# A change to a kernel

A Trainium2 kernel in raw Bass. Each change is traced through the code before it is run; then its result is given, and at the end why.

## The inputs

From the reference program:

~~~python
D_MODEL = 1024
BATCH = 1
SEQ = 256
DEPTH = 2
GRID_W = 64
CTX_LEN = 256
N_DIFF_HEADS = 6
DIFF_HEAD_DIM = 64
DIFF_V_DIM = 2 * DIFF_HEAD_DIM
N_FOURIER_GROUPS = 4
FOURIER_GROUP_DIM = 64
ATTN_QK_W = N_DIFF_HEADS * 2 * DIFF_HEAD_DIM
ATTN_V_W = N_DIFF_HEADS * DIFF_V_DIM
FOURIER_W = N_FOURIER_GROUPS * FOURIER_GROUP_DIM
EVEN_IN_W = 2 * ATTN_QK_W + ATTN_V_W + FOURIER_W
EVEN_MIX_W = ATTN_V_W + FOURIER_W
CONV_K = 3
N_EXPERTS = 16
EC_CAPACITY_FACTOR = 2
D_EXPERT = 1024
ROPE_BASE = 10000.0
Q_BLOCK = 128
EPS = 1e-6
N_EVEN = (DEPTH + 1) // 2
N_ODD = DEPTH // 2
DEPTH_2 = 1
N_MEM = 256
MIX_WIDTH = D_MODEL
M_HEADS = 4
M_WIDTH = MIX_WIDTH // 2
M_DV = M_WIDTH // M_HEADS
M_DK = M_DV // 2
CONV_K_2 = 4
CHUNK = 64
F_BIAS_LO = 3.0
F_BIAS_HI = 6.0
A_HEADS = 4
A_DV = 128
A_WIDTH = A_HEADS * A_DV
Q_LORA = 256
KV_LORA = 128
NOPE_DIM = 128
ROPE_DIM = 64
A_QK = NOPE_DIM + ROPE_DIM
ROPE_THETA = 10000.0
IN_COLS = sum(IN_SPLITS)
X_HEADS = 4
X_HD = 128
def setup_inputs(seed=0):
    out = dict(first_inputs(seed))
    for name, value in second_inputs(seed + 1).items():
        if name != "x":
            out[name + "_2"] = value
    return out
def setup_inputs(seed=0):
    import zlib
    import numpy as np
    out = dict(_drawn_inputs(seed))
    spreads = {}
    factors = {'norm_mix': 3.496,
     'norm_ffn': 4.217,
     'attn_q_norm': 8.0,
     'attn_k_norm': 8.0,
     'lam_k1': 4.058,
     'lam_q2': 4.459,
     'lam_k2': 6.682,
     'attn_subln': 5.81,
     'norm_mix_g_2': 2.934,
     'conv_b_2': 5.713,
     'b_igate_2': 197.112,
     'm_out_g_2': 29.011,
     'cq_norm_g_2': 7.738,
     'ckv_norm_g_2': 4.293,
     'qk_norm_q_2': 6.693,
     'qk_norm_k_2': 7.789,
     'a_out_g_2': 18.761,
     'norm_x_g_2': 8.0,
     'norm_mem_g_2': 8.0,
     'xq_norm_g_2': 8.0,
     'xk_norm_g_2': 8.0,
     'norm_ffn_g_2': 13.04}
    for name, (base, spread) in spreads.items():
        noise = np.random.default_rng([zlib.crc32(name.encode()), seed]).standard_normal(out[name].shape)
        drawn = base * np.exp(spread * noise) if base else spread * noise
        out[name] = __import__('jax').numpy.asarray(drawn.astype(out[name].dtype))
    for name, factor in factors.items():
        out[name] = (out[name] * factor).astype(out[name].dtype)
    return out
~~~

## The kernel

This version passes the check below. Parts that the changes do not touch are left out, as marked.

~~~python
from contextlib import ExitStack
import numpy as np
import concourse.bass as bass
from concourse import mybir
ALU = mybir.AluOpType
ACT = mybir.ActivationFunctionType
AX = mybir.AxisListType.X
F32 = mybir.dt.float32
F32R = mybir.dt.float32r
I32 = mybir.dt.int32
P = 128
D = 1024
SEQ = 256
TT = SEQ // P
KD = D // P
EPS = 1e-6
NEXP = 16
CAP = 2 * SEQ // NEXP
UNIT = 2048
SLOTS = 12
# ... lines 21 to 24 left out
TABLE = {}
# ... lines 26 to 29 left out
    TABLE[_name] = (_at, _n)
    _at += _n
TABLE_COLS = _at
ROWS = {}
# ... lines 34 to 42 left out
def constant_table():
    t = np.zeros((P, TABLE_COLS), np.float32)
    def put(name, a):
        at, n = TABLE[name]
# ... lines 47 to 70 left out
    pick = np.zeros((P, 4, P))
    for h in range(4):
        pick[h, h] = 1.0
    put("pick", pick.reshape(P, 512))
    pick = np.zeros((P, 4, P))
# ... lines 76 to 79 left out
class Signal:
    def __init__(self, sem):
        self.sem, self.given, self.taken = sem, 0, {}
    def give(self, ins):
        self.given += 1
        ins.then_inc(self.sem, 1)
        return self.given
    def take(self, eng, n=1):
        self.taken[eng.engine] = self.taken.get(eng.engine, 0) + n
        eng.wait_ge(self.sem, self.taken[eng.engine])
FF_ORDER = [("ff1", 0)]
for _u in range(1, 16):
    FF_ORDER += [("ff1", _u), ("ff2", _u - 1)]
# ... lines 93 to 102 stand in the diff
        for u in range(n):
            src = a[first + 256 * u:first + 256 * u + 256, :].rearrange("(a p) n -> p a n", p=P)
# ... lines 105 to 155 left out
def build(nc, w, out):
    ctx = ExitStack()
    with ctx:
        def sb(name, shape, dt=F32):
            return ctx.enter_context(nc.sbuf_tensor(name, shape, dt))
        def sem(name):
            return ctx.enter_context(nc.semaphore(name))
        with nc.sbuf_tensor("ring_split", [P, SLOTS, UNIT], F32R) as ring_split:
            pass
        ring = sb("ring", [P, SLOTS, UNIT])
        with nc.sbuf_tensor("table_split", [P, TABLE_COLS + 3072], F32R) as table_split:
            pass
        table = sb("table", [P, TABLE_COLS + 3072])
        x = sb("x", [P, TT, D])
        xn = sb("xn", [P, TT, D])
        with nc.sbuf_tensor("hT_split", [P, KD, SEQ], F32R) as hT_split:
            pass
        hT = sb("hT", [P, KD, SEQ])
# ... lines 174 to 186 left out
        with nc.sbuf_tensor("scratch_split", [P, 13824], F32R) as scratch_split:
            pass
        scratch = sb("scratch", [P, 13824])
        def carve(base, kb, *shape, parts=P):
            n = int(np.prod(shape))
            at = int(kb * 256)
            v = base[0:parts, at:at + n]
            if len(shape) == 1:
                return v
            names = "abcd"[:len(shape)]
            return v.rearrange(f"p ({' '.join(names)}) -> p {' '.join(names)}",
                               **{c: s for c, s in zip(names, shape)})
        S = scratch[:, :]
        XN = xn[:, :, :].rearrange("p t d -> p (t d)")
# ... lines 201 to 203 left out
        def tab(name, *shape):
            at, n = TABLE[name]
# ... lines 206 to 211 left out
        ident = tab("ident")
# ... lines 213 to 216 left out
        mask_q, mask_k = tab("mask_q", TT, SEQ), tab("mask_k", TT, SEQ)
        pick, pick_ada = tab("pick", 4, P), tab("pick_ada", 4, P)
# ... lines 219 to 226 left out
        def vcol(name, k=0, n=1):
            at = ROWS[name][0] + k
# ... lines 229 to 256 left out
        table_tile = carve(TB, TABLE["mask_q"][0] / 256.0, UNIT)
# ... lines 258 to 277 left out
        hm, oa = carve(S, 0, TT, 512), carve(S, 4, TT, 512)
# ... lines 279 to 285 left out
        kxT, qx = carve(S, 32, 4, SEQ), carve(S, 36, TT, 512)
        qxT, ox, oxT = carve(S, 40, 4, SEQ), carve(S, 48, TT, 512), carve(S, 44, 4, SEQ)
# ... lines 288 to 293 left out
        banks = [ctx.enter_context(nc.psum_tensor(f"bank{b}", [P, 512], F32)) for b in range(8)]
        landed = [sem(f"landed{s}") for s in range(SLOTS)]
        extra_landed = [sem(f"extra_landed{i}") for i in range(EXTRA)]
        unit_read = sem("unit_read")
        full = [sem(f"full{b}") for b in range(8)]
        free = [sem(f"free{b}") for b in range(8)]
        loads = {n: sem(f"load_{n}") for n in ("table", "ident", "x", "ctx", "rows", "cond", "ada", "ada0.1", "ada0.2", "trig", "late", "ada1.0", "ada1.1", "ada1.2", "small", "mem", "qk_maps", "mask")}
        stored = sem("stored")
        v_step, s_step, p_step = Signal(sem("v_step")), Signal(sem("s_step")), Signal(sem("p_step"))
        signals = {}
        def sig(name):
            if name not in signals:
                signals[name] = Signal(sem(name))
            return signals[name]
        place, turns, nxt, ada_open = {}, [0] * 8, [0], [True]
        def tile(pe, name, bank=None):
            if bank is None:
                if nxt[0] % 8 == 7 and ada_open[0]:
                    nxt[0] += 1
                bank = nxt[0] % 8
                nxt[0] += 1
            if turns[bank]:
                pe.wait_ge(free[bank], turns[bank])
            turns[bank] += 1
            assert name not in place, name
            place[name] = (bank, turns[bank])
            return banks[bank]
        def done(name, ins):
            ins.then_inc(full[place[name][0]], 1)
        def product(eng, name):
            b, n = place[name]
            eng.wait_ge(full[b], n)
            return banks[b]
        def copied(eng, name):
            b, n = place[name]
            eng.wait_ge(free[b], n)
# ... lines 330 to 334 left out
        seat, n_unit = {}, 0
# ... lines 336 to 360 left out
        def seating(g):
            return seats[g]
        spare = [ring[:, (base[2] + i) % SLOTS, :] for i in range(SLOTS - TAIL)]
        mem_raw, mem_n, memT = carve(spare[0], 0, TT, D), carve(spare[1], 0, TT, D), carve(spare[2], 0, KD, SEQ)
        kx, vx = carve(spare[3], 0, TT, 512), carve(spare[3], 4, TT, 512)
        part2 = carve(S, 39, TT, D)
# ... lines 367 to 385 stand in the diff
        decay, pmT = carve(spare[0], 0, 4, 2, SEQ), carve(spare[1], 0, 4, 2, SEQ)
        w_parts = [[[ring_split[:, (base[1 + p] + at + i) % SLOTS, :] for i in (a, a + 1)] for a in (0, 2)]
                   for p, at in enumerate((TAIL, 0))]
# ... lines 389 to 395 left out
        release = {}
        def whole(tile_):
            return tile_[:, 0:D], tile_[:, D:2 * D]
        def expert_unit(l, e, s):
# ... lines 400 to 404 left out
            q, filled = seats[seat[f"moe{l}"] + i][:2]
            return whole(ring[:, q, :]), landed[q], e * 16 + 16 * (filled - (1 if i >= TURN and not isinstance(e, int) else 0))
        def slot(pe, key, *shape):
            q, filled, _ = seating(seat[key])
            pe.wait_ge(landed[q], 16 * filled)
            a, b = shape
            return ring[:, q, 0:a * b].rearrange("p (a b) -> p a b", a=a)
# ... lines 412 to 416 left out
        def unit_done_with(key, name):
            b, n = place[name]
            release[seat[key]] = (full[b], n)
        block = ctx.enter_context(nc.Block())
        squares_given = {}
        MOE_READ = sem("moe_read")
        gathered, rows_copied, rows_turned = sem("gathered"), sem("rows_copied"), sem("rows_turned")
        xs_scaled, picked = sem("xs_scaled"), sem("picked")
        xs_ready, rep_ready = sem("xs_ready"), sem("rep_ready")
        rep_turned, comb_ready = sem("rep_turned"), sem("comb_ready")
        silu_ready, act_ready = sem("silu_ready"), sem("act_ready")
        act_turned, actT_ready = sem("act_turned"), sem("actT_ready")
        y_ready, combined = sem("y_ready"), sem("combined")
# ... lines 430 to 445 left out
        def pe_natural(pe, key, name, lhs, kk, width, last=True, ks=None, need=None, bank=None):
            ks = ks or range(kk)
            W = slot(pe, key, kk, width)
            T = tile(pe, name, bank=bank)
            for t in range(TT):
                for k in ks:
                    if need and t == 0 and k % 2 == 0:
                        copied(pe, f"{need}.{(k - ks[0]) // 2}")
                    mm = nc.tensor.matmul(T[:, t * 256:t * 256 + width], lhs[:, k, t * P:(t + 1) * P],
                                          W[:, k, :], start=(k == ks[0]), stop=(k == ks[-1]))
            done(name, mm)
            if last:
                unit_done_with(key, name)
# ... lines 459 to 477 left out
        def pe_in0(pe, u, name, h, parts=None):
            T, hi, lo = tile(pe, name), in0_hi[u % 2], in0_lo(u)
# ... lines 480 to 491 left out
            in0_read[u] = (full[place[name][0]], place[name][1])
            release[seat[("in0", u)]] = in0_read[u]
# ... lines 494 to 500 stand in the diff
            hi, lo = late_hi(n), late_unit(n, ring_split)
            whole_bank = len(ts) == TT
            for i, (ht, wt) in enumerate(((h[0], hi), (h[0], lo), (h[1], hi))):
                for k2 in range(0, kk, 2):
                    if rows and i != 1:
                        sig(rows[i // 2]).take(pe)
                    for t in ts:
                        for k in (k2, k2 + 1):
                            mm = nc.tensor.matmul(T[:, t * 256:t * 256 + 256], ht[:, k, t * P:(t + 1) * P], wt[:, k, :],
                                                  start=(i + k == 0 and t == ts[0]), stop=(i == 2 and k == kk - 1),
                                                  skip_group_check=True)
            if TT - 1 in ts:
                done(name, mm)
                late_read[n] = (full[place[name][0]], place[name][1])
                release[seat[key]] = late_read[n]
        def pe_turned(pe, key, name, rhs, kk, need=None):
            W = slot(pe, key, kk, 256)
# ... lines 518 to 526 left out
        def pe_ada(pe, l, ch, u):
# ... lines 528 to 531 left out
            W = slot(pe, (f"ada{l}.{ch}", u), 2, D)
# ... lines 533 to 551 left out
        def pe_gate(pe, l, ch, at=(None, None)):
# ... lines 553 to 558 left out
        def pe_attend(pe, name, n_it, keys, score, value, beside=None):
# ... lines 560 to 588 left out
        def pe_split_unit(pe, p, n):
            sig("w_split").take(pe)
            release[seat[SPLIT_ORDER[p][n]]] = (sig("w_split").sem, sig("w_split").taken[pe.engine])
            return [z[n % 2].rearrange("p (k n) -> p k n", k=KD) for z in w_parts[p]]
        def pe_split_first(pe, p, name, h, bank):
            T = tile(pe, name, bank=bank)
            hi, lo = (z[0].rearrange("p (k n) -> p k n", k=KD) for z in w_parts[p])
# ... lines 596 to 613 left out
        def pe_turned_split(pe, p, n, name, h, bank=None):
# ... lines 615 to 617 left out
            hi, lo = pe_split_unit(pe, p, n)
# ... lines 619 to 627 left out
        def pe_natural_split(pe, p, n, name, h, bank=None):
            hi, lo = pe_split_unit(pe, p, n)
# ... lines 630 to 664 left out
        def pe_moe(pe, l):
# ... lines 666 to 700 left out
            def expert(e):
# ... lines 702 to 714 left out
                for m in range(2):
                    for k in range(KD):
                        if k % 2 == 0:
                            W, there_sem, count = expert_unit(l, e, 4 * m + k // 2)
# ... lines 719 to 736 left out
                for j in range(4):
                    W, there_sem, count = expert_unit(l, e, 8 + j)
# ... lines 739 to 770 left out
        def _(pe):
            pe.wait_ge(loads["ident"], 16)
# ... lines 773 to 809 left out
            def fourier(part):
                if part < 2:
                    copied(pe, "in0.9")
                    pe.wait_ge(loads["table"], 16)
# ... lines 814 to 893 left out
            pe_router_turn(pe, 0, 3)
# ... lines 895 to 903 stand in the diff
                                          start=True, stop=True)
                done(f"n1.{b}", mm)
            for n, (part, u) in enumerate(CONV_ORDER):
# ... lines 907 to 951 left out
            pe.wait_ge(loads["mask"], 32)
# ... lines 953 to 978 left out
            W = slot(pe, ("ukv", 0), 1, D)
# ... lines 980 to 999 left out
            W = slot(pe, ("uq", 0), 2, 768)
# ... lines 1001 to 1015 left out
            for u in (4, 5):
# ... lines 1017 to 1023 stand in the diff
                for g in range(2):
# ... lines 1025 to 1029 left out
            for g in range(2):
                T = tile(pe, f"qrT{g}")
                for n in range(4):
                    h, t = 2 * g + n // 2, n % 2
                    mm = nc.tensor.transpose(T[0:64, n * P:(n + 1) * P], qa[:, t, h * 192 + P:(h + 1) * 192], ident)
                done(f"qrT{g}", mm)
            T = tile(pe, "krT")
# ... lines 1037 to 1043 stand in the diff
                copied(pe, n)
# ... lines 1045 to 1055 stand in the diff
                nc.tensor.matmul(T[:, 0:n], qaT[:, h, t * P:(t + 1) * P], kaT[:, h, 0:n], start=True, stop=False)
                return nc.tensor.matmul(T[:, 0:n], qrT[:, h, t * P:(t + 1) * P], krT[:, 0:n],
                                        start=False, stop=True)
# ... lines 1059 to 1069 stand in the diff
                if u >= 1:
                    sig("x_ready").take(pe)
                    pe_turn_part(pe, "n3", u - 1)
# ... lines 1073 to 1079 stand in the diff
            for n in ("kxT.0", "kxT.1", "qxT.0", "qxT.1"):
                copied(pe, n)
# ... lines 1082 to 1084 left out
                      lambda i, b: vx[:, b, (i // 2) * P:(i // 2 + 1) * P])
            for i in range(8):
# ... lines 1087 to 1093 stand in the diff
            sig("x_ready").take(pe)
            pe_turn_part(pe, "n4", 3)
            acc = [tile(pe, f"ff2.{i}", bank=4 + i) for i in range(4)]
            for n, (name, u) in enumerate(FF_ORDER):
                if name == "ff1":
                    pe_turned_split(pe, 1, n, f"ff1.{u}", (h_hi, h_lo), bank=u % 4)
                else:
                    sig("w_split").take(pe)
                    release[seat[(name, u)]] = (sig("w_split").sem, sig("w_split").taken[pe.engine])
                    hi, lo = (z[n % 2].rearrange("p (a n) -> p a n", a=2) for z in w_parts[1])
# ... lines 1104 to 1117 left out
        ss = stat(12)
# ... lines 1119 to 1133 left out
        ATT = {"b": (lambda i: i % 2 + 1, oa), "c": (lambda i: 2, ox)}
# ... lines 1135 to 1140 left out
        def plain(name, k0=0):
            return lambda k: (vcol(name, k - k0), None)
        @block.vector
        def _(v):
            V = nc.vector
            def step(ins):
                v_step.give(ins)
                v.wait_ge(v_step.sem, v_step.given)
            def give(name, ins):
                sig(name).give(ins)
                v.wait_ge(sig(name).sem, sig(name).given)
# ... lines 1152 to 1172 left out
            def turned(name, dst, mod, tiles, k0=0):
                for b in tiles:
                    T = product(v, f"{name}.{b}")
                    for i in range(2):
                        k = k0 + 2 * b + i
                        g, s = mod(k)
                        ins = V.tensor_scalar(dst[:, k, :], T[:, i * SEQ:(i + 1) * SEQ], g, s, ALU.mult,
                                              *(() if s is None else (ALU.add,)))
                    empty(v, f"{name}.{b}", ins)
            def group_norm(src, n, width, sq, stats, at):
                step(V.tensor_tensor(sq, src, src, ALU.mult))
                step(V.tensor_reduce(stats[:, at:at + n], sq, AX, ALU.add))
# ... lines 1185 to 1225 left out
            def residual(name, n, gated, last, part=None, between=None, beside=None):
# ... lines 1227 to 1230 left out
                if gated is not None and part is not None:
                    for u in range(n):
                        copied(v, f"{part[1]}.{u}")
                        buf, xs_ = (z[:, :, u * 256:(u + 1) * 256] for z in (part[0], x))
# ... lines 1235 to 1239 left out
                for u in range(n):
                    xs_ = x[:, :, u * 256:(u + 1) * 256]
                    if part is not None:
                        buf, parts = part
                        copied(v, f"{parts}.{u}")
                        buf = buf[:, :, u * 256:(u + 1) * 256]
# ... lines 1246 to 1272 left out
                give("mean_ready", V.tensor_scalar(ss[:, 0:2], ss[:, 0:2], 1.0 / D, EPS, ALU.mult, ALU.add))
# ... lines 1274 to 1301 left out
                def take(e, n):
                    rank = bc(tab("rank").unsqueeze(1), [P, n, CAP])
                    for t in range(TT):
                        ins = V.tensor_tensor(take_p[:, t, e:e + n, :],
                                              bc(order_n[:, t, e:e + n].unsqueeze(2), [P, n, CAP]), rank, ALU.is_equal)
                        step(ins)
                    own = take_p[:, :, e:e + n, :].rearrange("p t e c -> p t (e c)")
                    return V.tensor_tensor(own, own, bc(row_scale.unsqueeze(2), [P, 2, n * CAP]), ALU.mult)
# ... lines 1310 to 1375 left out
            def rest_of_weights(p, n):
                q, filled, _ = seating(seat[SPLIT_ORDER[p][n]])
                hi, lo = w_parts[p]
                v.wait_ge(landed[q], 16 * filled)
                sig("w_hi").take(v)
                give("w_split", V.tensor_tensor(lo[n % 2], ring[:, q, :], hi[n % 2], ALU.subtract))
# ... lines 1382 to 1433 left out
            nm, es = (z.rearrange("p (b m) -> p b m", b=2) for z in (nmax, esum))
# ... lines 1435 to 1556 left out
            v.wait_ge(loads["mem"], 16)
# ... lines 1558 to 1560 left out
            for u in range(2):
# ... lines 1562 to 1564 left out
                for k in (2 * u, 2 * u + 1):
                    step(V.tensor_scalar(ucT[:, k, :], u_pad[:, k, 0:SEQ], vcol("conv_w_2", k), None, ALU.mult))
                    for i in (1, 2, 3):
                        ins = V.scalar_tensor_tensor(out=ucT[:, k, :], in0=u_pad[:, k, i:i + SEQ],
                                                     scalar=vcol("conv_w_2", 4 * i + k), in1=ucT[:, k, :],
                                                     op0=ALU.mult, op1=ALU.add)
# ... lines 1571 to 1576 stand in the diff
                    sig(given).take(v)
                    for k in (2 * b, 2 * b + 1):
                        ins = V.scalar_tensor_tensor(out=lo[:, k, :], in0=T[:, k % 2 * SEQ:(k % 2 + 1) * SEQ],
                                                     scalar=mod(k)[0], in1=hi[:, k, :], op0=ALU.mult, op1=ALU.subtract)
                        if k % 2 == 0:
                            step(ins)
# ... lines 1583 to 1589 stand in the diff
                T = product(v, f"in2.{u}")[:, :].rearrange("p (t h n) -> p t h n", t=2, h=2)
                for t in range(TT):
# ... lines 1592 to 1607 left out
            sq2 = carve(XN, 4, 1024)
# ... lines 1609 to 1645 left out
            v.wait_ge(loads["mask"], 32)
# ... lines 1647 to 1677 left out
            for h in range(4):
                for t in range(TT):
# ... lines 1680 to 1692 stand in the diff
                    b3 = buf[:, t, :].rearrange("p (h d) -> p h d", d=P)
                    ins = V.tensor_tensor(b3, b3, bc(ss[:, 4 * t:4 * t + 4].unsqueeze(2), [P, 4, P]), ALU.mult)
                return ins
# ... lines 1696 to 1723 left out
            step(norm4(hm, sq2, keys_turned))
# ... lines 1725 to 1730 stand in the diff
                    n = keys(i) * P
                    T = product(v, f"{name}s{i}")[:, 0:n]
                    if name == "b":
                        empty(v, f"{name}s{i}", V.tensor_tensor(att_sc[:, i % 2, 0:n], T, mask_q[:, i % 2, 0:n], ALU.add))
# ... lines 1735 to 1748 left out
                for i in range(11):
# ... lines 1750 to 1755 left out
                    beside[name](i)
# ... lines 1757 to 1776 stand in the diff
            for u in range(2):
                T = product(v, f"qx.{u}")[:, :].rearrange("p (t n) -> p t n", t=2)
                own = qx[:, :, u * 256:u * 256 + 256]
                empty(v, f"qx.{u}", V.tensor_tensor(own, T, bc(rs3.unsqueeze(2), [P, 2, 256]), ALU.mult))
                sq = sqx[:, 0:512].rearrange("p (t n) -> p t n", t=2)
# ... lines 1782 to 1787 stand in the diff
            step(V.reciprocal(qn, qn))
            attend("c")
            for b in range(2):
                T = product(v, f"oxT.{b}")
                sig("ox_hi").take(v)
                empty(v, f"oxT.{b}", V.tensor_tensor(ox_lo[:, 2 * b:2 * b + 2, :].rearrange("p k s -> p (k s)"), T[:, :],
# ... lines 1794 to 1799 stand in the diff
                    sig("h4_hi").take(v)
                    for i in range(2):
                        k = 2 * b + i
                        ins = V.scalar_tensor_tensor(out=h_lo[:, k, :], in0=T[:, i * SEQ:(i + 1) * SEQ],
                                                     scalar=vcol("norm_ffn_g_2", k), in1=h_hi[:, k, :],
                                                     op0=ALU.mult, op1=ALU.subtract)
                        if i == 0:
                            step(ins)
# ... lines 1808 to 1815 stand in the diff
            step(V.tensor_scalar(rs4, rs4, 1.0 / D, EPS, ALU.mult, ALU.add))
            step(V.reciprocal(rs4, rs4))
            for n, (name, u) in enumerate(FF_ORDER):
# ... lines 1819 to 1836 left out
        def _(s):
            A = nc.scalar
            def step(ins):
                s_step.give(ins)
                s.wait_ge(s_step.sem, s_step.given)
# ... lines 1842 to 1879 left out
            def turned(name, dst, mod, tiles, k0=0):
                for b in tiles:
                    T = product(s, f"{name}.{b}")
                    for i in range(2):
                        k = k0 + 2 * b + i
                        g, sh = mod(k)
                        src = T[:, i * SEQ:(i + 1) * SEQ]
                        if sh is None:
                            ins = A.activation(dst[:, k, :], src, ACT.Copy, scale=g)
                        else:
                            ins = A.activation(dst[:, k, :], src, ACT.Identity, bias=sh, scale=g)
                    empty(s, f"{name}.{b}", ins)
# ... lines 1892 to 1895 left out
            def moe(l):
# ... lines 1897 to 1900 left out
                for b in range(4):
                    bank, n = place[f"moe_acc{l}.{b}"]
                    s.wait_ge(free[bank], n - 1)
                    A.activation(banks[bank][:, :], table[:, 0:512], ACT.Copy, scale=0.0).then_inc(full[bank], 1)
# ... lines 1905 to 1908 left out
                def expert(e):
                    first = isinstance(e, int) and l == 0
                    s.wait_ge(gathered, e + (e0 + 1))
                    A.copy(xg_s, banks[2][:, 0:256]).then_inc(rows_copied, 1)
# ... lines 1913 to 1915 left out
                    A.activation(silu_s, banks[0][:, 0:256], ACT.Silu).then_inc(silu_ready, 1)
                    s.wait_ge(act_turned, e + (e0 + 1))
                    A.copy(actT.rearrange("p b c -> p (b c)"), banks[1][:, 0:256]).then_inc(actT_ready, 1)
# ... lines 1919 to 1921 left out
            def round_weights(p, n):
                if n >= 2:
                    s.wait_ge(*unit_parts_read[p][n - 2])
                q, filled, _ = seating(seat[SPLIT_ORDER[p][n]])
                s.wait_ge(landed[q], 16 * filled)
# ... lines 1927 to 1929 left out
            s.dma_start(ident, w["constants"][:, 0:P]).then_inc(loads["ident"], 16)
# ... lines 1931 to 1939 left out
            def rounded_rows(name, h, hi):
                for i in range(2):
                    half = slice(4 * i, 4 * i + 4)
# ... lines 1943 to 1945 left out
            def round_in0(u):
                if u >= 2:
                    s.wait_ge(*in0_read[u - 2])
                q, filled, _ = seating(seat[("in0", u)])
# ... lines 1950 to 1958 left out
            s.dma_start(table[:, early], w["constants"][:, early]).then_inc(loads["trig"], 16)
# ... lines 1960 to 1971 left out
            for u in range(3, 6):
# ... lines 1973 to 1980 left out
                else:
                    s.dma_start(table[:, rest], w["constants"][:, rest]).then_inc(loads["table"], 16)
# ... lines 1983 to 2001 left out
            nm, es = (z.rearrange("p (b m) -> p b m", b=2) for z in (nmax, esum))
# ... lines 2003 to 2039 left out
            s.wait_ge(MOE_READ, 12 * NEXP)
# ... lines 2041 to 2082 left out
            s.wait_ge(loads["mem"], 16)
            s.wait_ge(MOE_READ, 12 * (2 * NEXP - 1) + 2)
# ... lines 2085 to 2087 left out
            def convolved(k):
                sig("conv_ready").take(s)
# ... lines 2090 to 2095 stand in the diff
                    for k in (2 * b, 2 * b + 1):
                        ins = A.activation(hi[:, k, :], T[:, k % 2 * SEQ:(k % 2 + 1) * SEQ], ACT.Copy, scale=mod(k)[0])
                    sig(given).give(ins)
            def round_late(n):
                key = LATE[n][0]
                for m in LATE_BEHIND[n]:
# ... lines 2102 to 2109 stand in the diff
            sig("absf_ready").take(s)
            step(A.activation(g_rows2[:, 1, :], g_rows2[:, 0, :], ACT.Exp, scale=-1.0))
# ... lines 2112 to 2127 left out
            for k in (2, 3):
                T = product(s, f"ukv.{k}")
                empty(s, f"ukv.{k}", A.copy(kv[:, 1, (k - 2) * 512:(k - 1) * 512], T[:, :]))
# ... lines 2131 to 2140 stand in the diff
                T = product(s, f"in2.{u}")[:, :].rearrange("p (t n) -> p t n", t=2)
                for t in range(TT):
# ... lines 2143 to 2153 left out
            roots(ss, 8)
            for g in range(2):
# ... lines 2156 to 2162 stand in the diff
                keys, _ = ATT[name]
                for i in range(9):
# ... lines 2165 to 2177 left out
                    if i >= 1:
# ... lines 2179 to 2182 left out
                        empty(s, f"{name}p{j}", A.copy(att_eT[:, j % 2, 0:n], T[:, 0:n]))
# ... lines 2184 to 2208 stand in the diff
                if i >= 2:
                    rounded("n3", "h3_hi", h3_hi, plain("norm_x_g_2"), (i - 2,))
                sig("x_ready").take(s)
# ... lines 2212 to 2229 stand in the diff
                for i in range(2):
# ... lines 2231 to 2251 left out
        def _(g):
            for name, a in ROW_SOURCES(w).items():
                at, n = ROWS[name]
                g.dma_start(vec_rows[at:at + n, :], a).then_inc(loads["rows"], 16)
            g.dma_start(ffn_rows, w["norm_ffn"].rearrange("l (u q) -> (l u) q", q=SEQ)).then_inc(loads["rows"], 16)
            g.wait_ge(landed[seats[7][0]], 16)
# ... lines 2258 to 2281 left out
            for c in (1, 2):
                p_step.give(nc.gpsimd.memset(ada_rows[1][c], 0.0))
                g.wait_ge(p_step.sem, p_step.given)
                load_ada_bias(g, 1, c, loads[f"ada1.{c}"])
            product(g, "gate0.2.1")
# ... lines 2287 to 2298 stand in the diff
                before = seating(g)[2]
                if AHEAD <= g < TAIL:
                    sp.wait_ge(landed[seats[g - AHEAD][0]], 16)
                if before is not None:
                    sp.wait_ge(*release[before])
            def load_expert(l, e, s):
# ... lines 2305 to 2307 left out
                dst, there_sem, _ = expert_unit(l, e, s)
                if dst is two_halves:
                    for a in range(2):
                        sp.dma_start(dst[a], rows[a::2, :]).then_inc(there_sem, 16)
                    return
                tile_ = extra[l][s] if isinstance(e, int) and e == 1 and s < EXTRA else \
                    ring[:, seats[seat[f"moe{l}"] + (s if isinstance(e, int) and e == 0 else (s + TURN) % SLOTS)][0], :]
                sp.dma_start(tile_, rows.rearrange("(p a) n -> p (a n)", a=2)).then_inc(there_sem, 16)
            for item in units:
# ... lines 2317 to 2321 left out
                if item in ("moe0", "moe1"):
                    l = int(item[-1])
                    g0, e0 = seat[item], NEXP * l
# ... lines 2325 to 2327 left out
                    for s in range(SLOTS + 1):
                        for i in turn_of.get(s, ()):
                            if left[i] == "squares":
                                sp.wait_ge(sig("squares_ready").sem, squares_given[l])
# ... lines 2332 to 2337 left out
                        if l == 0 and s < SLOTS - TAIL:
                            sp.wait_ge(*in0_read[9 if s < 3 else 8])
                        if l == 1 and s >= TAIL:
                            sp.wait_ge(*unit_parts_read[0][len(CONV_ORDER) - 1])
                        load_expert(l, 0, s)
                    for s in range(EXTRA, SLOTS):
                        sp.wait_ge(MOE_READ, 12 * e0 + s - EXTRA + 1)
                        load_expert(l, 1, s)
                    for s in range(SLOTS):
                        sp.wait_ge(MOE_READ, 12 * e0 + (TURN + s + 1 if s < EXTRA else 13 + s))
                        load_expert(l, 2, s)
                    with sp.Fori(3, NEXP) as e:
                        for s in range(SLOTS):
                            sp.wait_ge(MOE_READ, e * 12 + (12 * (e0 - 1) + s + 1))
                            load_expert(l, e, s)
# ... lines 2353 to 2364 stand in the diff
                room(g)
# ... lines 2366 to 2371 stand in the diff
                sp.dma_start(out[0, t * P:(t + 1) * P, cols], x[:, t, cols]).then_inc(stored, 16)
            sp.wait_ge(stored, 64)
# ... lines 2374 to 2385 left out
EXTRA = 10
# ... lines 2387 to 2416 left out
~~~

## The check

Each version is built for the chip and then run in the instruction-level simulator with its race detector on. The run must end, and the outputs must be finite and agree with the reference within bounds. A version can fail by a data race, a semaphore race, a deadlock, NaN or inf, wrong values, a read of memory that it has not written, or a refusal by the build. The simulator fills memory that was never written with NaN and refuses most reads of bytes that still belong to an earlier tile. The race detector takes semaphore waits and drains, with what follows from them, as order. Queue order serves between TensorE's matmuls and transposes, except in the row-tile case below; on another engine it does not order a compute instruction's write after an earlier compute instruction's read, whatever the distance. It also counts as data races, when nothing orders them, two engines on one PSUM bank and 32-partition quadrant, reads included; two matmuls from different row tiles of one tiling mode into one bank and quadrant; and two Pool instructions in which different Q7 cores both read or both write the same 16 partitions, the cores being counted from each operand's start partition. A wait on an engine's compute instruction covers its earlier compute instructions. Most reads of SBUF or PSUM bytes last written under another tensor's name are refused, padding included.

## Change 1, to the kernel above

~~~diff
--- before.py
+++ after.py
@@ -93,10 +93,9 @@
 FF_ORDER.append(("ff2", 15))
 CONV_ORDER = [(_part, _u) for _part in ("conv_c", "conv_u", "conv_b", "out1") for _u in range(4)]
 SPLIT_ORDER = (CONV_ORDER, FF_ORDER)
-LATE = [(("kvx", _u), 0, 8) for _u in range(4)] + [(("out2", _u), 0, 4) for _u in range(4)] + \
-       [(("out2", _u), 4, 4) for _u in range(4)] + [(("qx", _u), 0, 8) for _u in range(2)] + \
-       [(("ox", _u), 0, 4) for _u in range(4)]
-LATE_BEHIND = [(), (), (0,), (1,), (2,), (3,), (2,), (3,), (4,), (5,), (6,), (7,), (8, 10), (9, 11), (13,), (13,), (14,), (15,)]
+LATE = [(("out2", _u), 0, 4) for _u in range(4)] + [(("out2", _u), 4, 4) for _u in range(4)] + \
+       [(("qx", _u), 0, 8) for _u in range(2)] + [(("ox", _u), 0, 4) for _u in range(4)]
+LATE_BEHIND = [(), (), (), (), (0,), (1,), (2,), (3,), (), (4, 6), (5, 7), (5, 7), (9,), (9,)]
 def weight_units(w):
     units = []
     def rows(name, a, first, n):
@@ -367,19 +366,20 @@
         at_free = TABLE_COLS / 256.0
         TBR, HTR = table_split[:, :], hT_split[:, :, :]
         spare_hi = [ring_split[:, (base[2] + i) % SLOTS, :] for i in range(3)]
-        mem_hi, mem_lo = carve(spare_hi[2], 0, KD, SEQ), carve(TBR, at_free, KD, SEQ)
         hm_hi, hm_lo = HTR[:, 0:4, :], carve(TBR, at_free + 8, 4, SEQ)
         oa_hi, oa_lo = HTR[:, 4:8, :], carve(TBR, at_free, 4, SEQ)
         h3_hi, h3_lo = HTR, carve(TBR, at_free + 4, KD, SEQ)
         ox_hi, ox_lo = carve(scratch_split[:, :], 44, 4, SEQ), carve(TBR, at_free, 4, SEQ)
         late_read = {}
         def late_hi(n):
+            if n >= 12:
+                return HTR[:, 4 * (n % 2):4 * (n % 2) + 4, :]
             kk = LATE[n][2]
-            if n < 14:
-                half = 0 if kk == 8 else (n - 4) % 4 // 2
-                v = spare_hi[n % 2][:, half * 1024:half * 1024 + kk * 256]
-                return v.rearrange("p (k n) -> p k n", k=kk)
-            return HTR[:, 4 * (n % 2):4 * (n % 2) + 4, :]
+            tile_, half = {8: (2, 0), 9: (0, 0), 10: (1, 0), 11: (1, 1)}.get(n, (n % 2, n % 4 // 2))
+            v = spare_hi[tile_][:, half * 1024:half * 1024 + kk * 256]
+            return v.rearrange("p (k n) -> p k n", k=kk)
+        def late_signal(n, kind):
+            return sig(("query_" if LATE[n][0][0] == "qx" else "late_") + kind)
         def late_unit(n, tensor):
             key, k0, kk = LATE[n]
             return tensor[:, seating(seat[key])[0], k0 * 256:(k0 + kk) * 256].rearrange("p (k n) -> p k n", k=kk)
@@ -494,7 +494,7 @@
         def pe_late(pe, n, name, h, rows=None, ts=range(TT), bank=None):
             key, k0, kk = LATE[n]
             if 0 in ts:
-                sig("late_split").take(pe)
+                late_signal(n, "split").take(pe)
                 T = tile(pe, name, bank=bank)
             else:
                 T = banks[place[name][0]]
@@ -895,9 +895,12 @@
             pe_router_logits(pe, 0, 3)
             pe_moe(pe, 0)
             pe_ada_cols(pe, 1, 1)
-            sig("diag_ready").take(pe)
             for b in range(4):
                 T = tile(pe, f"n1.{b}")
+                if b == 0:
+                    for _ in range(5):
+                        nc.tensor.matmul(T[:, 0:256], ident, x[:, 0, 0:256], start=True, stop=True)
+                    sig("diag_ready").take(pe)
                 for i in range(4):
                     k = 2 * b + i // 2
                     mm = nc.tensor.matmul(T[:, i * P:(i + 1) * P], x[:, i % 2, k * P:(k + 1) * P], diag[:, i % 2, :],
@@ -1017,7 +1020,7 @@
                 pe_natural(pe, ("in2", u), f"in2.{u}", hT, KD, 256)
             for b in range(4):
                 copied(pe, f"nm.{b}")
-            pe_late(pe, 0, "kvx.0", (mem_hi, mem_lo))
+            pe_natural(pe, ("kvx", 0), "kvx.0", memT, KD, 256)
             sig("qk_ready").take(pe)
             for i, src in enumerate((qa, kv)):
                 hw = 192 if i == 0 else 256
@@ -1037,7 +1040,7 @@
             for t in range(TT):
                 mm = nc.tensor.transpose(T[0:64, t * P:(t + 1) * P], kr[:, t, :], ident)
             done("krT", mm)
-            pe_late(pe, 1, "kvx.1", (mem_hi, mem_lo))
+            pe_natural(pe, ("kvx", 1), "kvx.1", memT, KD, 256)
             sig("hm_ready").take(pe)
             pe_turn_rows(pe, "hmT", hm, 4)
             for n in ("qk2T0.0", "qk2T0.1", "qk2T1.0", "qk2T1.1", "qrT0", "qrT1", "krT"):
@@ -1045,11 +1048,18 @@
             def beside_attention(i):
                 if 1 <= i <= 4:
                     u, t = 2 + (i - 1) // 2, (i - 1) % 2
-                    pe_late(pe, u, f"kvx.{u}", (mem_hi, mem_lo), ts=(t,))
+                    W = slot(pe, ("kvx", u), KD, 256)
+                    T = banks[place[f"kvx.{u}"][0]] if t else tile(pe, f"kvx.{u}")
+                    for k in range(KD):
+                        mm = nc.tensor.matmul(T[:, t * 256:t * 256 + 256], memT[:, k, t * P:(t + 1) * P], W[:, k, :],
+                                              start=(k == 0), stop=(k == KD - 1))
+                    if t:
+                        done(f"kvx.{u}", mm)
+                        unit_done_with(("kvx", u), f"kvx.{u}")
                 elif i == 7:
                     for b in range(2):
                         copied(pe, f"hmT.{b}")
-                    pe_late(pe, 4, "out2m.0", (hm_hi, hm_lo))
+                    pe_late(pe, 0, "out2m.0", (hm_hi, hm_lo))
             def score2(T, i):
                 h, t = i // 2, i % 2
                 n = (t + 1) * P
@@ -1059,11 +1069,11 @@
             pe_attend(pe, "b", 8, lambda i: i % 2 + 1, score2,
                       lambda i, b: kv[:, b, (i // 2) * 256 + P:(i // 2) * 256 + 256], beside_attention)
             for u in range(1, 4):
-                pe_late(pe, 4 + u, f"out2m.{u}", (hm_hi, hm_lo))
+                pe_late(pe, u, f"out2m.{u}", (hm_hi, hm_lo))
             sig("oa_ready").take(pe)
             pe_turn_rows(pe, "oaT", oa, 4)
             for u in range(4):
-                pe_late(pe, 8 + u, f"out2.{u}", (oa_hi, oa_lo), ("oa_hi", "oa_lo") if u == 0 else None)
+                pe_late(pe, 4 + u, f"out2.{u}", (oa_hi, oa_lo), ("oa_hi", "oa_lo") if u == 0 else None)
                 if u == 1:
                     sig("kx_ready").take(pe)
                     pe_turn_rows(pe, "kxT", kx, 4)
@@ -1073,7 +1083,7 @@
             sig("x_ready").take(pe)
             pe_turn_part(pe, "n3", 3)
             for u in range(2):
-                pe_late(pe, 12 + u, f"qx.{u}", (h3_hi, h3_lo), ("h3_hi", "h3_lo") if u == 0 else None)
+                pe_late(pe, 8 + u, f"qx.{u}", (h3_hi, h3_lo), ("h3_hi", "h3_lo") if u == 0 else None)
             copied(pe, "qx.0")
             copied(pe, "qx.1")
             pe_turn_rows(pe, "qxT", qx, 4)
@@ -1087,7 +1097,7 @@
                 copied(pe, f"co{i}")
             pe_turn_rows(pe, "oxT", ox, 4)
             for u in range(4):
-                pe_late(pe, 14 + u, f"ox.{u}", (ox_hi, ox_lo), ("ox_hi", "ox_lo") if u == 0 else None)
+                pe_late(pe, 10 + u, f"ox.{u}", (ox_hi, ox_lo), ("ox_hi", "ox_lo") if u == 0 else None)
                 if u >= 1:
                     sig("x_ready").take(pe)
                     pe_turn_part(pe, "n4", u - 1)
@@ -1571,6 +1581,7 @@
                         if i < 3:
                             step(ins)
                     give("conv_ready", ins)
+            turned("nm", memT, plain("norm_mem_g_2"), (0, 2))
             def rest_of_turned(name, given, lo, hi, mod, tiles, last=None):
                 for b in tiles:
                     T = product(v, f"{name}.{b}")
@@ -1583,7 +1594,14 @@
                     empty(v, f"{name}.{b}", ins)
                     if last:
                         give(last, V.tensor_copy(st[:, 248:249], ident[:, 0:1]))
-            rest_of_turned("nm", "mem_hi", mem_lo, mem_hi, plain("norm_mem_g_2"), range(4))
+            def rest_late(n):
+                key = LATE[n][0]
+                q, filled, _ = seating(seat[key])
+                v.wait_ge(landed[q], 16 * filled)
+                late_signal(n, "hi").take(v)
+                done_ = late_signal(n, "split")
+                done_.give(V.tensor_tensor(late_unit(n, ring_split), late_unit(n, ring), late_hi(n), ALU.subtract))
+                v.wait_ge(done_.sem, done_.given)
             def row_scaled(dst, T, n):
                 return V.tensor_tensor(dst, T, bc(rs2.unsqueeze(2), [P, 2, n]), ALU.mult)
             def values(u):
@@ -1680,13 +1698,19 @@
                     ins = V.tensor_scalar(hm[:, t, h * P:(h + 1) * P], dens[h][:, t, 0:P],
                                           den[:, 8 + 4 * t + h:9 + 4 * t + h], None, ALU.mult)
                 empty(v, f"mo{h}", ins)
+            def norm4_sums(buf, sq, t):
+                group_norm(buf[:, t, :].rearrange("p (h d) -> p h d", d=P), 4, P,
+                           sq[:, 512 * t:512 * t + 512].rearrange("p (h d) -> p h d", d=P), ss, 4 * t)
+            def norm4_means():
+                give("mean_ready", V.tensor_scalar(ss[:, 0:8], ss[:, 0:8], 1.0 / P, EPS, ALU.mult, ALU.add))
             def norm4(buf, sq, between=None):
                 for t in range(TT):
-                    group_norm(buf[:, t, :].rearrange("p (h d) -> p h d", d=P), 4, P,
-                               sq[:, 512 * t:512 * t + 512].rearrange("p (h d) -> p h d", d=P), ss, 4 * t)
-                give("mean_ready", V.tensor_scalar(ss[:, 0:8], ss[:, 0:8], 1.0 / P, EPS, ALU.mult, ALU.add))
+                    norm4_sums(buf, sq, t)
+                norm4_means()
                 if between is not None:
                     between()
+                return norm4_scaled(buf)
+            def norm4_scaled(buf):
                 sig("root_ready").take(v)
                 step(V.reciprocal(ss[:, 0:8], ss[:, 0:8]))
                 for t in range(TT):
@@ -1725,6 +1749,7 @@
             copied(v, "in2.4")
             copied(v, "in2.5")
             give("hm_ready", V.tensor_tensor(hm, hm, og, ALU.mult))
+            turned("hmT", hT, plain("m_out_g_2"), (0,))
             def attend(name):
                 keys, dst = ATT[name]
                 def maxima(i):
@@ -1757,20 +1782,38 @@
             def beside_b(i):
                 if i == 1:
                     rest_of_turned("hmT", "hm_hi", hm_lo, hm_hi, plain("m_out_g_2"), range(2))
-                elif i == 4:
+                elif i == 2:
                     for n in range(2):
                         copied(v, f"kvx.{n}")
-                    give("kx_ready", norm4(kx, sq2))
+                    norm4_sums(kx, sq2, 0)
+                elif i == 3:
+                    norm4_sums(kx, sq2, 1)
+                    norm4_means()
+                elif i == 4:
+                    rest_late(0)
+                elif i == 5:
+                    give("kx_ready", norm4_scaled(kx))
+                    rest_late(1)
+                elif i == 6:
+                    rest_late(2)
+                elif i == 7:
+                    rest_late(8)
+                elif i == 8:
+                    rest_late(3)
             beside = {"b": beside_b, "c": lambda i: None}
             attend("b")
-            give("oa_ready", norm4(oa, sq2))
+            give("oa_ready", norm4(oa, sq2, lambda: rest_late(4)))
+            rest_late(5)
             rest_of_turned("oaT", "oa_hi", oa_lo, oa_hi, plain("a_out_g_2"), range(2), "oa_lo")
+            rest_late(6)
+            rest_late(7)
             sqx = carve(S, 48, 1024)
             def rest_of_h3(tiles):
                 rest_of_turned("n3", "h3_hi", h3_lo, h3_hi, plain("norm_x_g_2"), tiles, "h3_lo")
             residual("out2", 4, None, "x_ready", (part2, "out2m"), lambda: turned(
                 "kxT", kxT, lambda k: (vcol("xk_norm_g_2"), None), (0,)), lambda: rest_of_h3((0,)))
             rest_of_h3((1, 2, 3))
+            rest_late(9)
             sig("squares_ready").take(v)
             step(V.tensor_reduce(rs3, pieces[:, :, 0:4], AX, ALU.add))
             rms(rs3, [(0, 2, D)])
@@ -1782,6 +1825,9 @@
                 step(V.tensor_tensor(sq, own, own, ALU.mult))
                 step(V.tensor_reduce(qn.rearrange("p (t h) -> p t h", t=2)[:, :, 2 * u:2 * u + 2],
                                      sqx[:, 0:512].rearrange("p (t h n) -> p t h n", t=2, h=2), AX, ALU.add))
+                if u == 0:
+                    rest_late(10)
+                    rest_late(11)
             s2 = SC2["c"] ** 2
             give("mean_ready", V.tensor_scalar(qn, qn, 1.0 / (P * s2), EPS / s2, ALU.mult, ALU.add))
             sig("root_ready").take(v)
@@ -1794,6 +1840,8 @@
                                                      ox_hi[:, 2 * b:2 * b + 2, :].rearrange("p k s -> p (k s)"),
                                                      ALU.subtract))
                 give("ox_lo", V.tensor_copy(st[:, 248:249], ident[:, 0:1]))
+            rest_late(12)
+            rest_late(13)
             def rest_of_rows(quarters):
                 for b in quarters:
                     T = product(v, f"n4.{b}")
@@ -1808,8 +1856,10 @@
                     empty(v, f"n4.{b}", ins)
                     give("h4_split", V.tensor_copy(st[:, 249:250], ident[:, 0:1]))
             rest_of_weights(1, 0)
-            rest_of_weights(1, 1)
-            residual("ox", 4, None, "x_ready", beside=lambda: rest_of_rows((0, 1)))
+            def beside_ox():
+                rest_of_weights(1, 1)
+                rest_of_rows((0, 1))
+            residual("ox", 4, None, "x_ready", beside=beside_ox)
             rest_of_rows((2, 3))
             sig("squares_ready").take(v)
             step(V.tensor_reduce(rs4, pieces[:, :, 0:4], AX, ALU.add))
@@ -2090,6 +2140,7 @@
                 sig("uc_ready").give(A.activation(ucT[:, k, :], ucT[:, k, :], ACT.Silu, bias=vcol("conv_b_2", k)))
             convolved(0)
             convolved(1)
+            turned("nm", memT, plain("norm_mem_g_2"), (1, 3))
             def rounded(name, given, hi, mod, tiles):
                 for b in tiles:
                     T = product(s, f"{name}.{b}")
@@ -2102,8 +2153,7 @@
                     s.wait_ge(*late_read[m])
                 q, filled, _ = seating(seat[key])
                 s.wait_ge(landed[q], 16 * filled)
-                sig("late_hi").give(A.copy(late_hi(n), late_unit(n, ring)))
-            rounded("nm", "mem_hi", mem_hi, plain("norm_mem_g_2"), range(4))
+                late_signal(n, "hi").give(A.copy(late_hi(n), late_unit(n, ring)))
             convolved(2)
             convolved(3)
             load_table(ACT.Exp)
@@ -2131,10 +2181,6 @@
             for i in (2, 3):
                 T = product(s, f"uq.{i}")
                 empty(s, f"uq.{i}", A.copy(qa[:, 1, (i - 2) * 384:(i - 1) * 384], T[:, 0:384]))
-            copied(s, "ms3")
-            round_late(0)
-            product(s, "mo3")
-            round_late(1)
             roots(ss24, 24)
             sig("r2_ready").take(s)
             for u in (4, 5):
@@ -2156,7 +2202,6 @@
                 T = product(s, f"qrT{g}")
                 empty(s, f"qrT{g}", A.copy(qrT[:, 2 * g:2 * g + 2, :].rearrange("p h s -> p (h s)"), T[0:64, :]))
             load_table(ACT.Exp)
-            round_late(2)
             keys_values(1)
             rounded("hmT", "hm_hi", hm_hi, plain("m_out_g_2"), range(2))
             def attend(name):
@@ -2184,25 +2229,25 @@
                     if name == "b":
                         if i in (2, 4):
                             keys_values(1 + i // 2)
+                        if i < 4:
+                            round_late(i)
                         if i == 4:
                             roots(ss, 8)
                             load_table(ACT.Exp)
-                        if i in (1, 4, 5, 6, 7):
-                            round_late(3 if i == 1 else i)
+                        if i == 6:
+                            round_late(8)
                         if i == 7:
                             part_out("out2m", 0, part2)
-                            round_late(8)
-                    if name == "c" and i in (2, 4):
-                        round_late(13 + i // 2)
+                            round_late(4)
             attend("b")
             part_out("out2m", 1, part2)
             roots(ss, 8)
-            round_late(9)
+            round_late(5)
             part_out("out2m", 2, part2)
-            round_late(10)
+            round_late(6)
             part_out("out2m", 3, part2)
             rounded("oaT", "oa_hi", oa_hi, plain("a_out_g_2"), range(2))
-            round_late(11)
+            round_late(7)
             turned("kxT", kxT, lambda k: (vcol("xk_norm_g_2"), None), (1,))
             load_table(ACT.Sqrt)
             for i in range(4):
@@ -2212,18 +2257,20 @@
                 ins = piece_squares((i,), 256)
             sig("squares_ready").give(ins)
             rounded("n3", "h3_hi", h3_hi, plain("norm_x_g_2"), (2, 3))
-            round_late(12)
-            round_late(13)
+            round_late(9)
             roots(rs3, 2)
+            round_late(10)
+            round_late(11)
             turned("qxT", qxT, lambda k: (vcol("xq_norm_g_2"), None), (0, 1))
             roots(qn, 8)
             attend("c")
+            round_late(12)
             for b in range(2):
                 T = product(s, f"oxT.{b}")
                 sig("ox_hi").give(A.copy(ox_hi[:, 2 * b:2 * b + 2, :].rearrange("p k s -> p (k s)"), T[:, :]))
-            round_late(16)
-            round_late(17)
+            round_late(13)
             round_weights(1, 0)
+            s.wait_ge(*late_read[11])
             round_weights(1, 1)
             for b in range(4):
                 T = product(s, f"n4.{b}")
@@ -2287,12 +2334,6 @@
             for i, name in enumerate(("wq_m_2", "wk_m_2")):
                 g.dma_start(wqk_m[:, i, :, :], w[name][0].rearrange("h d e -> d h e"),
                             allow_slow_non_contiguous=True).then_inc(loads["qk_maps"], 16)
-            for n, (key, _, _) in enumerate(LATE):
-                q, filled, _ = seating(seat[key])
-                g.wait_ge(landed[q], 16 * filled)
-                sig("late_hi").take(g)
-                sig("late_split").give(nc.gpsimd.tensor_tensor(late_unit(n, ring_split), late_unit(n, ring), late_hi(n),
-                                                               ALU.subtract))
         @block.sync
         def _(sp):
             def room(g):
@@ -2353,12 +2394,7 @@
                     for s in range(SLOTS):
                         release[g0 + SLOTS * (NEXP - 1) + s] = (MOE_READ, 12 * (e0 + NEXP - 1) + s + 1)
                     if l == 1:
-                        sp.wait_ge(*release[g0 + SLOTS * (NEXP - 1)])
-                        sp.dma_start(mem_raw, w["mem_2"][0].rearrange("(t p) d -> p t d", p=P)).then_inc(
-                            loads["mem"], 16)
-                        for name, n in (("pick", 1024), ("mask_q", 512)):
-                            at = TABLE[name][0]
-                            sp.dma_start(table[:, at:at + n], w["constants"][:, at:at + n]).then_inc(loads["mask"], 16)
+                        behind_in2 = release[g0 + SLOTS * (NEXP - 1)]
                     continue
                 key, src, (a, b) = item
                 g = seat[key]
@@ -2366,6 +2402,12 @@
                 q = seating(g)[0]
                 sp.dma_start(ring[:, q, 0:a * b].rearrange("p (a b) -> p a b", a=a),
                              src if len(src.shape) == 3 else src.unsqueeze(1)).then_inc(landed[q], 16)
+                if key == ("in2", 1):
+                    sp.wait_ge(*behind_in2)
+                    sp.dma_start(mem_raw, w["mem_2"][0].rearrange("(t p) d -> p t d", p=P)).then_inc(loads["mem"], 16)
+                    for name, n in (("pick", 1024), ("mask_q", 512)):
+                        at = TABLE[name][0]
+                        sp.dma_start(table[:, at:at + n], w["constants"][:, at:at + n]).then_inc(loads["mask"], 16)
             for b in range(4):
                 t, cols = b // 2, slice((b % 2) * 512, (b % 2) * 512 + 512)
                 sp.wait_ge(sig("out_ready").sem, b + 1)
~~~

### Trace

1. Hunks in order.
- LATE drops the four kvx units; 14 entries remain. LATE_BEHIND is rewritten for them.
- mem_hi and mem_lo go; late_hi gets a new tile map (spare_hi 0, 1, 2 and HTR); late_signal splits the signals into "late_" and "query_".
- pe_late takes the named signal.
- Five warm-up matmuls into n1.0's bank read x before diag_ready.
- kvx.0 to kvx.3 become plain fp32 products of memT and the ring slots.
- pe_late indices shift by 4.
- Vector turns nm tiles 0 and 2 into memT; Scalar turns 1 and 3.
- rest_late on Vector replaces the Pool subtraction.
- norm4 is split into sums, means and scaling.
- A line `turned("hmT", hT, plain("m_out_g_2"), (0,))` is added on Vector after hm_ready.
- beside_b is spread over i = 1 to 8; rest_late calls are placed; rest_of_weights(1, 1) moves into beside_ox.
- Scalar's round_late calls are re-placed; late_read[11] is waited before round_weights(1, 1).
- The Pool loop is removed; the mem and mask loads move behind ("in2", 1).

2. LATE indices. Entries 0–3 are the out2 lower halves, 4–7 the upper halves, 8–9 qx, 10–13 ox. late_hi gives 0:(tile 0, half 0), 1:(1,0), 2:(0,1), 3:(1,1), 4:(0,0), 5:(1,0), 6:(0,1), 7:(1,1), 8: tile 2, 9: tile 0 whole, 10:(1,0), 11:(1,1), 12 and 13 the HTR halves. LATE_BEHIND has 14 items: 4 behind 0, 5 behind 1, 6 behind 2, 7 behind 3, 9 behind 4 and 6, 10 and 11 behind 5 and 7, 12 and 13 behind 9. Each reuse has its last reader. For 8, tile 2 held memT; Scalar reaches i == 6 after `keys_values(1 + i // 2)` at i = 4, which is for kvx.3, the last memT reader. That helper's body is left out, but its name and place agree with a product wait. Closes as far as printed.

3. Is the order of the "late_" counts the same on the three engines? Scalar gives hi for 0, 1, 2, 3 (i < 4), 4 (i == 7), 5, 6, 7, 10, 11, 12, 13. Vector takes hi and gives split for 0, 1, 2, 3, 4 (between in norm4(oa)), 5, 6, 7, 10, 11, 12, 13. PE takes 0, 1–3, 4–7, 10–13. "query_" goes 8, 9 on all three. The counts agree, and the separate signal is what lets 8 be rounded before 4. Closes.

4. Could the late chain cycle? PE's out2m.0 at i = 7 needs split 0, which Vector gives at its i = 4. Scalar's round_late(4) at i = 7 needs late_read[0], out2m.0, which needs no later Scalar work. Vector's rest_late(4) comes after attend b. No cycle shows.

5. memT. `turned("nm", memT, ..., (0, 2))` on Vector and `(1, 3)` on Scalar write different k pairs, from different tiles nm.b. PE waits `copied(pe, f"nm.{b}")` for all four before kvx.0. memT lies in ring and is read as ring. Closes.

6. Weight split. round_weights(1, 1) writes hi[1], the spare 1 tile that held late 10 and 11; `s.wait_ge(*late_read[11])` covers both, since matmuls complete in order. round_weights(1, 0) writes tile 0, which held late 9; round_late(12) already waited on 9. lo[1] is spare 3 (kx, vx), written in beside_ox after attend c. Closes.

7. The new hmT line. Vector:
`give("hm_ready", V.tensor_tensor(hm, hm, og, ALU.mult))`
`turned("hmT", hT, plain("m_out_g_2"), (0,))`.
turned runs `T = product(v, "hmT.0")`, which waits full[b] ≥ n, then for i = 0, 1 writes `dst[:, k, :]` with k = 0, 1: hT[:, 0:2, :], 2 × 256 fp32 = 2048 bytes per partition, and ends with `empty(v, "hmT.0", ins)`.
Scalar, after keys_values(1), runs `rounded("hmT", "hm_hi", hm_hi, ..., range(2))`: `T = product(s, "hmT.0")`, the same wait, then A.activation into hi[:, 0, :] and hi[:, 1, :], then `sig("hm_hi").give`. hm_hi is `HTR[:, 0:4, :]` with HTR = hT_split[:, :, :], allocated in a with block that closes just before `hT = sb("hT", ...)` of the same size, so the two name the same bytes.

8. Does anything order Vector's extra pass against Scalar's? Both need only PE's full for hmT.0 after PE's transposes. Scalar takes no signal that Vector gives between hm_ready and its rounding: rounded holds only product, the activations and the give. Vector's `sig(given).take(v)` of hm_hi stands in rest_of_turned, reached at i == 1 of beside_b, after this line. Vector's work before hm_ready precedes both, which does not help. keys_values(1) is left out, but it stands before rounded, and the extra Vector pass itself needs hmT.0, so a wait there could order it only on a signal given after the new line; turned ends in `empty` alone, and Scalar's rounded reads full, not free.
So Vector and Scalar read the bank of hmT.0 without order, on all 128 partitions, and both write the same SBUF bytes without order. The Trainium skill's PSUM page says that two engines on one bank and quadrant collide, ScalarE read with VectorE read included. That is a data race by either access. The only existing order was Scalar read, hm_hi, Vector read in rest_of_turned.

9. Further effect of that line: hmT.0 is emptied twice, here and in rest_of_turned, so free[b] runs one ahead. `copied(pe, "hmT.0")` at i = 7 can be met by the early increment, and later tile() waits on that bank pass one turn early. If Vector writes last, rest_of_turned reads hm_hi bytes last written under hT, a name refusal. These all lie behind the unordered pair in step 8.

10. Warm-up matmuls. `nc.tensor.matmul(T[:, 0:256], ident, x[:, 0, 0:256], ...)` now read x before `sig("diag_ready").take(pe)`. Do they meet the Vector update of x after the experts? The wait in pe_ada_cols and the bank's free wait are left out or unknown, so this stays possible and is not settled here.

11. Moved loads. mem_raw goes out after in2.1's load, with `sp.wait_ge(*behind_in2)` kept; Scalar and Vector still wait `loads["mem"]` and `loads["mask"]` 32. Closes.

12. Weighing. The late renumbering, the signals, the memT product and the weight split hold. The Vector pass over hmT.0 into hT stands beside Scalar's rounding of the same bank into the same bytes with no wait between, on every schedule. Its name refusal and extra free increment depend on timing and come later. The forecast is a data race, with the PSUM bank and hT bytes as the place.

Verdict before the run: it fails with a data race (chance of passing: 4 in 100).

### Result

The version failed with a data race.

~~~text
PsumBankConflict: PSUM bank conflict (core 0): Activation READ(bank2) and the earlier DVE READ(bank2) both use PSUM bank 2, partitions 0-31, and nothing orders them: the earlier instruction is DVE instruction #952 and engine Activation is only synchronized with DVE instructions through #950.
Prior Instruction I-7500 : DVE TensorScalarPtr out=[dt.float32@hT_set+256:[[2048, 128], [1, 256]]] in=[dt.float32@bank2_set+256:[[512, 128], [1, 256]], dt.float32@vec_set+94:[[108, 128], [1, 1]]] op0=AluOpType.mult reverse0=False op1=AluOpType.bypass reverse1=False apply_transpose=False is_tensor_scalar_addr=False is_scalar_tensor_tensor=False is_tensor_tensor_scan=False negate_second_output=False  update:S[free2]++1
Current Instruction I-8938 : ACT Activation wait:S[full2]>=30 out=[dt.float32r@hT_split_set:[[2048, 128], [1, 256]]] in=[dt.float32@bank2_set:[[512, 128], [1, 256]], 0, dt.float32@vec_set+93:[[108, 128], [1, 1]], 0] func=ActivationFunctionType.Copy 
~~~

## Trying a fix

Step 7 names the added hmT line and step 8 the missing order. The message is that pair: DVE #952 reads bank2 into hT with an update of free2, and Activation reads bank2 into hT_split, synchronized only through #950. The rounding and `rest_of_turned` already serve hmT, so the extra pass has to go.

~~~diff
--- before.py
+++ after.py
@@ -1750,5 +1750,4 @@
             copied(v, "in2.5")
             give("hm_ready", V.tensor_tensor(hm, hm, og, ALU.mult))
-            turned("hmT", hT, plain("m_out_g_2"), (0,))
             def attend(name):
                 keys, dst = ATT[name]
~~~

Without the line, Vector reads the bank of hmT.0 only in `rest_of_turned`, after taking hm_hi, so the bank, the hT bytes and the count of free2 are in order again. Nothing reads a plain hT copy of hmT, since out2m uses hm_hi and hm_lo. What remains is that the first fault may hide another: the warm-up matmuls read x before diag_ready, and the left-out waits decide that. The counts of the late signals agree. Chance of passing: 85 in 100.

The patched version passed the check.

The run confirms that deleting the line removes the bank conflict and that the rest of the change passes; the patched version was not run on a chip. The patch cures the fault: it takes out the unordered reader and adds no wait. It gives up only Vector's extra pass over hmT.0, whose copy no printed line uses. The check does not test the other hunks one by one. No other place to mend shows.

## Why change 1 failed

The deciding rule is that two engines on one PSUM bank and quadrant conflict, reads included; it comes from the check and from the Trainium skill's PSUM page. Before the change the take of `hm_hi` in `rest_of_turned` put Vector's read after Scalar's. On a chip, where these reads were not run, the page records `PSUM_COLLISION` and mostly wrong data for reads that overlap in time.

The trace in hindsight. Steps 7 and 8 decided it, and the message confirms the pair, the bank and the absence of a wait.

One detail goes beyond the printed lines and one is false; neither touches the verdict. Step 11 can be read as giving Scalar a wait on `loads["mask"]`: the printed waits for 32 are the PE's and Vector's, and Scalar's printed wait there is on `loads["mem"]`, so a Scalar wait on the mask could only stand in left-out lines. Step 12 says that the extra free increment depends on timing: the added pass ends in `empty` on every schedule, as step 9 says.

The message shows the early release of step 9, but the run stopped at the bank conflict and reported neither a wait let through early nor the name refusal. The patched version has neither cause, since the added pass is gone. The warm-up read of `x` left open in step 10 stands in the patched version too, so the check accepts it; its ordering lines are not printed.

Step 2 rested on the left-out body of `keys_values`, and step 8 argued around the same body for the hmT order. The message settles the latter, since it finds no order between the two reads. The passing run is consistent with what steps 2 to 6 and 11 conclude about the lines it keeps.

To carry over. When a line is added that reads a PSUM tile already read by another engine, look for an order between the two readers, direct or through other waits, and not just each reader's wait on the producer: two engines' unordered reads of one bank and quadrant are already a conflict. A second release of the tile also shifts its free count.
